# A change to a kernel

A Trainium2 kernel in raw Bass for eight cores. Each change is traced through the code before it is run; then its result is given, and at the end why.

## The inputs

From the reference program:

~~~python
D_MODEL = 1024
BATCH = 2
SEQ = 8192
DEPTH = 2
N_META = 16
CONV_WIDTH = 3
N_HEADS = 16
HEAD_DIM = 64
N_KV_HEADS = 4
Q_PER_KV = N_HEADS // N_KV_HEADS
WINDOW = 128
BLOCK = 128
ROPE_THETA = 10000.0
N_GROUPS = 4
EXPERTS_PER_GROUP = 8
N_EXPERTS = N_GROUPS * EXPERTS_PER_GROUP
TOP_K = 2
D_EXPERT = 256
N_A_LAYERS = DEPTH // 2
N_B_LAYERS = DEPTH - N_A_LAYERS
NORM_EPS = 1e-5
NEG_INF = -1e30
kernel_name = "yoco_shortconv_swa_sink_hier_moe"
def setup_inputs(seed: int = 0) -> dict:
    key = jax.random.key(seed)
    ks = jax.random.split(key, 21)
    D, F, E, G = D_MODEL, D_EXPERT, N_EXPERTS, N_GROUPS
    nrm = lambda k, s, sc: jax.random.normal(k, s, jnp.float32) * sc
    gain = lambda k, s: 1.0 + 0.02 * jax.random.normal(k, s, jnp.float32)
    return {
        "x": nrm(ks[0], (BATCH, SEQ, D), 1.0),
        "meta_tokens": nrm(ks[1], (N_META, D), 1.0),
        "conv_norm_g": gain(ks[2], (N_A_LAYERS, D)),
        "conv_w_in": nrm(ks[3], (N_A_LAYERS, D, 3 * D), D ** -0.5),
        "conv_w": nrm(ks[4], (N_A_LAYERS, CONV_WIDTH, D), CONV_WIDTH ** -0.5),
        "conv_w_out": nrm(ks[5], (N_A_LAYERS, D, D), D ** -0.5),
        "kv_norm_g": gain(ks[6], (D,)),
        "w_kv": nrm(ks[7], (D, 2 * N_KV_HEADS * HEAD_DIM), D ** -0.5),
        "attn_norm_g": gain(ks[8], (N_B_LAYERS, D)),
        "w_q": nrm(ks[9], (N_B_LAYERS, D, N_HEADS * HEAD_DIM), D ** -0.5),
        "w_o": nrm(ks[10], (N_B_LAYERS, N_HEADS * HEAD_DIM, D), (N_HEADS * HEAD_DIM) ** -0.5),
        "sinks": nrm(ks[11], (N_B_LAYERS, N_HEADS), 0.5),
        "ffn_norm_g": gain(ks[12], (DEPTH, D)),
        "router_group_w": nrm(ks[13], (DEPTH, D, G), D ** -0.5),
        "router_group_b": nrm(ks[14], (DEPTH, G), 0.01),
        "router_expert_w": nrm(ks[15], (DEPTH, D, E), D ** -0.5),
        "router_expert_b": nrm(ks[16], (DEPTH, E), 0.01),
        "w_gate": nrm(ks[17], (DEPTH, E, D, F), D ** -0.5),
        "w_up": nrm(ks[18], (DEPTH, E, D, F), D ** -0.5),
        "w_down": nrm(ks[19], (DEPTH, E, F, D), F ** -0.5),
        "final_norm_g": gain(ks[20], (D,)),
    }
~~~

## The kernel

This version passes the check below. Parts that the changes do not touch are left out, as marked.

~~~python
import numpy as np
from contextlib import ExitStack
import concourse.bass as bass
import concourse.mybir as mybir
from concourse.bass_utils import run_bass_kernel_spmd
F32 = mybir.dt.float32
BF16 = mybir.dt.bfloat16
ALU = mybir.AluOpType
AF = mybir.ActivationFunctionType
AX = mybir.AxisListType
D = 1024
NCH = 8
SEQ = 8192
NMETA = 16
HALO = 130
OWN = 2048
TT = HALO + OWN
NKV = TT - 2
NKB = NKV // 128
NE = 32
EPS = 1e-5
TW = 256
SAME_ENGINE_SYNC = True
CAP = 160
OVROWS = 2048
NSLOT = 32 * CAP + 16 * OVROWS
I32 = mybir.dt.int32
U16 = mybir.dt.uint16
def n_overflow(T):
    top = -(-(T - CAP) // 128)
    best = 0
    for k in range(1, 33):
        if k * (CAP + 1) > 2 * T:
            break
        best = max(best, min(k + (2 * T - k * (CAP + 1)) // 128, k * top))
    return best
CST = {}
NCST = 0
for _k, _n in (("base", 32), ("rest", 32), ("delta", 32), ("turn", 32), ("w4", 4), ("w32", 32), ("thr", 16), ("j", 40), ("i32", 32), ("one32", 32),
# ... lines 40 to 45 stand in the diff
L1_TILES = [(HALO + TW * k, TW) for k in range(OWN // TW)]
def tile_idx(t0):
    return 0 if t0 < HALO else 1 + (t0 - HALO) // TW
class Buf:
    __slots__ = ("name", "w", "r")
    def __init__(self, name):
        self.name = name
        self.w = None
        self.r = {}
class Tracker:
    def __init__(self, nc, es, same_engine_sync=True):
        self.nc = nc
        self.eng = {"pe": nc.tensor, "act": nc.scalar, "dve": nc.vector, "pool": nc.gpsimd, "sp": nc.sync}
        self.sem = {k: es.enter_context(nc.semaphore("s_" + k)) for k in ("pe", "act", "dve", "pool")}
        self.tick = {k: 0 for k in self.sem}
        self.waited = {}
        self.dsem = {}
        self.es = es
        self.same = same_engine_sync
        self.nwait = 0
        self.bounds = {}
    def bound(self, n):
        if n not in self.bounds:
            self.bounds[n] = self.nc.gpsimd.to_reg(n)
        return self.bounds[n]
# ... lines 71 to 93 left out
    def op(self, eng, fn, reads=(), writes=()):
        self.deps(eng, reads, writes)
        ins = fn(self.eng[eng])
        self.tick[eng] += 1
        t = self.tick[eng]
        ins.then_inc(self.sem[eng], 1)
        for b in reads:
            b.r[eng] = t
        for b in writes:
            b.w = (eng, t)
            b.r = {}
        return t
    def new_dsem(self, name):
        if name not in self.dsem:
            self.dsem[name] = [self.es.enter_context(self.nc.semaphore("d_" + name)), 0]
    def dma(self, queue, dsem, items):
        self.new_dsem(dsem)
        for (_, _, reads, writes) in items:
            self.deps(queue, reads, writes)
        sem = self.dsem[dsem][0]
        for (o, i, _, _) in items:
            self.eng[queue].dma_start(out=o, in_=i).then_inc(sem, 16)
            self.dsem[dsem][1] += 16
        cnt = self.dsem[dsem][1]
        for (_, _, reads, writes) in items:
            for b in reads:
                b.r[dsem] = cnt
            for b in writes:
                b.w = (dsem, cnt)
                b.r = {}
    def idma(self, dsem, items):
        self.new_dsem(dsem)
        for (_, _, _, _, _, reads, writes) in items:
# ... lines 127 to 135 left out
        for (_, _, _, _, _, reads, writes) in items:
# ... lines 137 to 141 left out
    def barrier(self, skip=()):
        for cons in ("pe", "act", "dve", "pool", "sp"):
# ... lines 144 to 149 left out
    def final_wait(self, dsems):
        for dn in dsems:
            s, cnt = self.dsem[dn]
            self._wait("sp", dn, cnt)
def build_program(debug=None):
    nc = bass.Bass("TRN2", target_bir_lowering=False)
    def din(name, shape, dt=F32):
        return nc.dram_tensor(name, list(shape), dt, kind="ExternalInput").ap()
    xT = din("xT", [D, TT])
    gains_d = din("gains", [128, 6, 8])
    ident_d = din("ident", [128, 128])
    w_in_d = din("w_in", [8, 128, 3 * D])
    cw_d = din("cw", [128, 8, 3])
    w_out_d = din("w_out", [D, D])
    wk_d = din("wk", [128, 2048])
    wv_d = din("wv", [128, 2048])
    wq_d = din("wq", [128, 8192])
    wo_d = din("wo", [128, 8192])
    sinkrow_d = din("sinkrow", [4, 512])
    vsink_d = din("vsink", [128, 128])
    mask_d = din("mask", [128, 256])
    cos_d = din("cos", [128, NKV])
    sin_d = din("sin", [128, NKV])
    kbias_d = din("kbias", [128, NKB])
    wr_d = din("wr", [2, D, 36])
    rb_d = din("rb", [2, 128, 36])
    wcat_d = [din("wcat%d" % l, [NE * 128, 6144]) for l in range(2)]
    cst_d = din("cst", [128, NCST])
# ... lines 178 to 183 stand in the diff
        tr = Tracker(nc, es, same_engine_sync=SAME_ENGINE_SYNC)
        _cnt = [0]
        def sb(stack, name, shape, dt):
            _cnt[0] += 1
            return stack.enter_context(nc.sbuf_tensor("sb%d_%s" % (_cnt[0], name), list(shape), dt))
        h = sb(es, "h", [128, NCH, TT], F32)
        hB = [Buf("h%d" % i) for i in range(9)]
        gains = sb(es, "gains_sb", [128, 6, 8], F32)
        ident = sb(es, "ident_sb", [128, 128], F32)
        onesb = sb(es, "onesb", [128, 128], BF16)
        epsb = sb(es, "epsb", [128, 1], F32)
        cB = Buf("consts")
        ps = es.enter_context(nc.psum_tensor("psb", [128, 4096], F32))
        psum = [ps[:, 512 * i:512 * (i + 1)] for i in range(8)]
        PB = [Buf("ps%d" % i) for i in range(8)]
        def ph(bank, half, n=256, parts=128):
            return psum[bank][0:parts, half * 256: half * 256 + n]
        xT3 = xT.rearrange("(c p) t -> p c t", p=128)
        tr.dma("pool", "xTa", [(h[:, :, 0:HALO], xT3[:, :, 0:HALO], (), hB[0:1])])
        tr.dma("sp", "init", [
            (gains[:], gains_d[:], (), [cB]),
            (ident[:], ident_d[:], (), [cB]),
        ])
        cst = sb(es, "cst_sb", [128, NCST], F32)
        identb = sb(es, "identb", [128, 128], BF16)
        triu = sb(es, "triu", [128, 128], BF16)
        ones1 = sb(es, "ones1", [128, 128], BF16)
        slot = [sb(es, "slot%d" % i, [128, NKB, 2], I32) for i in range(2)]
        slotw = [sb(es, "slotw%d" % i, [128, NKB, 2], F32) for i in range(2)]
        cnt = [sb(es, "cnt%d" % i, [128, 32], F32) for i in range(2)]
        slB = [Buf("slot%d" % i) for i in range(2)]
        cntB = [Buf("cnt%d" % i) for i in range(2)]
        xsB = [Buf("xs%d" % i) for i in range(4)]
        ysB = []
# ... lines 218 to 223 stand in the diff
            return arB[a // 1024:-(-b // 1024)]
        def slotB(p):
            return AR(p * 6144, (p + 1) * 6144)
        flat = arena[:, :, :].rearrange("p a b -> p (a b)")
        o_rx = [sb(es, "o_rx%d" % i, [128, NOV[i]], I32) for i in range(2)]
        o_rw = [sb(es, "o_rw%d" % i, [128, NOV[i]], I32) for i in range(2)]
        ovB = [Buf("ovf%d" % i) for i in range(2)]
        tr.dma("sp", "init", [(cst[:], cst_d[:], (), [cB])])
        def cc(k):
            a, n = CST[k]
            return cst[:, a:a + n]
        c_base, c_rest, c_delta, c_turn, c_w4, c_w32, c_thr, c_j, c_i32, c_one32, c_p = [
            cc(k) for k in ("base", "rest", "delta", "turn", "w4", "w32", "thr", "j", "i32", "one32", "p")]
        tr.op("dve", lambda e: e.tensor_copy(out=identb[:], in_=ident[:]), reads=[cB], writes=[cB])
        tr.op("dve", lambda e: e.tensor_copy(out=triu[:], in_=cc("triu")), reads=[cB], writes=[cB])
        tr.op("dve", lambda e: e.memset(ones1[:], 1.0), writes=[cB])
        tr.op("dve", lambda e: e.memset(onesb[:], 1.0 / D), writes=[cB])
        tr.op("dve", lambda e: e.memset(epsb[:], EPS), writes=[cB])
        def rmsnorm_stages(st, t0, n, gi, out_fn, xnB, scratch):
            sq, sqB, rstd, tB = scratch
            hb = hB[tile_idx(t0)]
            bank = st["ss"]
            def SQ(lo_, hi_):
                for c in range(lo_, hi_):
# ... lines 248 to 250 left out
            def SS(lo_, hi_):
                for c in range(lo_, hi_):
                    k = c % len(sq)
                    tr.op("pe", lambda e: e.matmul(ph(bank, 0, n), lhsT=onesb[:], rhs=sq[k][:, :n],
                                                   start=(c == 0), stop=(c == NCH - 1)),
                          reads=[sqB[k], cB], writes=[PB[bank]])
            def RS():
                tr.op("act", lambda e: e.activation(out=rstd[:, :n], in_=ph(bank, 0, n), func=AF.Ln,
                                                    bias=epsb[:, 0:1], scale=1.0),
                      reads=[cB], writes=[tB, PB[bank]])
                tr.op("act", lambda e: e.activation(out=rstd[:, :n], in_=rstd[:, :n], func=AF.Exp, scale=-0.5),
                      reads=[], writes=[tB])
            def XN():
                for c in range(NCH):
                    tr.op("dve", lambda e: e.scalar_tensor_tensor(out=out_fn(c), in0=h[:, c, t0:t0 + n],
                                                                  scalar=gains[:, gi, c:c + 1], in1=rstd[:, :n],
                                                                  op0=ALU.mult, op1=ALU.mult),
                          reads=[hb, tB, cB], writes=[xnB])
            return [lambda: SQ(0, 4), lambda: SS(0, 4), lambda: SQ(4, 8), lambda: (SS(4, 8), RS()), XN]
        def rmsnorm(st, t0, n, gi, out_fn, xnB, scratch):
            for f_ in rmsnorm_stages(st, t0, n, gi, out_fn, xnB, scratch):
                f_()
        def norm_scratch(stack, k=4):
            sq = [sb(stack, "sq%d" % i, [128, TW], BF16) for i in range(k)]
            sqB = [Buf("sq%d" % i) for i in range(k)]
            rstd = sb(stack, "rstd", [128, TW], F32)
            return (sq, sqB, rstd, Buf("nrm"))
        def wload(dst, src, wbuf):
            return [(dst[:, c, :], src[c * 128:(c + 1) * 128, :], (), [wbuf]) for c in range(NCH)]
        def dump_h():
# ... lines 281 to 290 stand in the diff
                cw = sb(st_, "cw", [128, 8, 3], F32)
                wB = Buf("convw")
                wB2 = Buf("convw2")
                def wcol(j, c, part):
                    a = (c * 3 + part) * 128
                    return arena[:, j // 2, (j % 2) * 3072 + a:(j % 2) * 3072 + a + 128]
                tr.dma("sp", "cwl", [(cw[:], cw_d[:], (), [wB])])
                wjB = [Buf("w_in%d" % j) for j in range(8)]
                for j in range(8):
                    if j == 1:
                        tr.dma("pool", "xTb0", [(h[:, :, HALO:HALO + TW], xT3[:, :, HALO:HALO + TW], (), hB[1:2])])
                    tr.dma("pool", "wA%d" % j, [(arena[:, j // 2, (j % 2) * 3072:(j % 2) * 3072 + 3072], w_in_d[j], (), [wjB[j]])])
                def load_xt(k):
                    tr.dma("pool", "xTb%d" % k, [(h[:, :, HALO + TW * k:HALO + TW * (k + 1)], xT3[:, :, HALO + TW * k:HALO + TW * (k + 1)],
                                                  (), [hB[1 + k]])])
                load_xt(1)
                tr.dma("pool", "wAo", wload(w_out, w_out_d, wB2))
                for k in range(2, OWN // TW):
# ... lines 309 to 314 stand in the diff
                ns = norm_scratch(st_)
                xn = [sb(st_, "xnA%d" % i, [128, NCH, TW], BF16) for i in range(2)]
                xnB = [Buf("xnA%d" % i) for i in range(2)]
                gcs = [sb(st_, "gcs%d" % i, [128, TW], F32) for i in range(2)]
                gcB = [Buf("gcs%d" % i) for i in range(2)]
                u = sb(st_, "u", [128, NCH, TW + 2], F32)
                uB = [Buf("u%d" % j) for j in range(NCH)]
                cv = [sb(st_, "cv_%d" % i, [128, TW], F32) for i in range(4)]
                gbs = [sb(st_, "gbs_%d" % i, [128, TW], F32) for i in range(4)]
                cvB = [Buf("cv_%d" % i) for i in range(4)]
                gbB = [Buf("gbs_%d" % i) for i in range(4)]
                y = [sb(st_, "y%d" % i, [128, NCH, TW], BF16) for i in range(2)]
                yB = [Buf("y%d" % i) for i in range(2)]
                tr.op("dve", lambda e: e.memset(u[:, :, 0:2], 0.0), writes=uB)
                S = dispatch_setup(st_, 0, L0_MOE_TILES, 1)
                psA = {"ss": 6}
                tiles = L0_CONV_TILES
                NT = len(tiles)
                def NORM(ti):
                    t0, n = tiles[ti]
                    return rmsnorm_stages(psA, t0, n, 0, lambda c: xn[ti % 2][:, c, :n], xnB[ti % 2], ns)
                def J_pe(ti, j):
                    t0, n = tiles[ti]
                    p2 = ti % 2
                    bA, bB = 2 * (j % 2), 2 * (j % 2) + 1
                    for part, (bank, half) in enumerate(((bA, 0), (bA, 1), (bB, 0))):
                        for c in range(NCH):
                            tr.op("pe", lambda e: e.matmul(ph(bank, half, n), lhsT=wcol(j, c, part), rhs=xn[p2][:, c, :n],
                                                           start=(c == 0), stop=(c == NCH - 1)),
                                  reads=[wjB[j], xnB[p2]] + AR(3072 * j, 3072 * j + 3072), writes=[PB[bank]])
# ... lines 345 to 377 left out
                def WOUT(ti, jos):
# ... lines 379 to 381 left out
                    for jo in jos:
                        bank = 4 + jo % 2
                        for c in range(NCH):
                            tr.op("pe", lambda e: e.matmul(ph(bank, 0, n), lhsT=w_out[:, c, jo * 128:(jo + 1) * 128],
                                                           rhs=y[p2][:, c, :n], start=(c == 0), stop=(c == NCH - 1)),
                                  reads=[wB2, yB[p2]], writes=[PB[bank]])
                        tr.op("dve", lambda e: e.tensor_tensor(out=h[:, jo, t0:t0 + n], in0=ph(bank, 0, n),
                                                               in1=h[:, jo, t0:t0 + n], op=ALU.add),
                              reads=[hb], writes=[hb, PB[bank]])
# ... lines 391 to 393 left out
                seq = [(ti, j) for ti in range(NT) for j in range(NCH)]
                plan = {}
                for d in range(NT):
                    k0 = 8 * (d + 1)
                    plan.setdefault(k0 + 3, []).append(lambda d=d: WOUT(d, range(0, 4)))
                    plan.setdefault(k0 + 4, []).append(lambda d=d: WOUT(d, range(4, 8)))
                    for i, f_ in enumerate(dispatch(0, d, S, 7, 7)):
                        plan.setdefault(k0 + 5 + i, []).append((i, f_))
                def lagged(k, fn, lag):
                    if 0 <= k - lag < len(seq):
                        fn(*seq[k - lag])
                nst = None
                last = max(plan)
                for k in range(last + 1):
                    if k < len(seq):
                        ti, j = seq[k]
                        if j == 0:
                            nst = NORM(ti + 1) if ti + 1 < NT else None
                        J_pe(ti, j)
                        E1(ti, j)
                    lagged(k, E2, 1)
                    lagged(k, E3, 2)
                    lagged(k, E4, 3)
                    if k < len(seq) and nst is not None and j in slot_:
                        nst[slot_[j]]()
                    todo = plan.get(k, [])
                    for f_ in [f for f in todo if not isinstance(f, tuple)]:
# ... lines 421 to 426 stand in the diff
                overflow_setup(st_, 0, S, u[:].rearrange("p c x -> p (c x)"), uB)
                tr.barrier(skip=WE)
        def dispatch_setup(st_, l, tiles, gi, ns=None, x32=None, nxr=4):
            NB = sum(n // 128 for (_, n) in tiles)
            S = {}
            S["tiles"], S["gi"], S["NB"] = tiles, gi, NB
            S["wr"] = sb(st_, "wr", [128, NCH, 36], F32)
            S["rb"] = sb(st_, "rb", [128, 36], F32)
            S["rB"] = Buf("routerw")
            tr.dma("sp", "wr%d" % l, [
                (S["wr"][:], wr_d[l].rearrange("(c p) f -> p c f", p=128), (), [S["rB"]]),
                (S["rb"][:], rb_d[l], (), [S["rB"]]),
            ])
            S["ns"] = norm_scratch(st_) if ns is None else ns
            S["xn32"], S["xn32B"] = (sb(st_, "xn32", [128, NCH, TW], F32)[:, :, :], Buf("xn32")) if x32 is None else x32
            S["nxr"] = nxr
            S["xnb"] = sb(st_, "xnb", [128, NCH, TW], BF16)
            S["xnbB"] = Buf("xnb")
            S["lgT"] = sb(st_, "lgT", [36, TW], F32)
            S["lgTB"] = Buf("lgT")
            S["xr"] = [sb(st_, "xr%d" % i, [128, D], BF16) for i in range(nxr)]
            S["xrB"] = [Buf("xr%d" % i) for i in range(nxr)]
            for k, w in (("lg", 36), ("gmax", 1), ("gm", 4), ("gsh", 4), ("gsum", 1), ("em", 32), ("sel1", 32),
                         ("sel2", 32), ("v1", 1), ("v2", 1), ("tm", 1), ("dv", 1), ("den", 1), ("val", 32),
                         ("tt", 32), ("pos", 32)):
# ... lines 452 to 458 left out
        def dispatch(l, ti, S, b_ss, b_rt):
# ... lines 460 to 511 left out
            def PICK_group(gl, el):
# ... lines 513 to 515 left out
                A(lambda e: e.activation(out=T("gsh"), in_=T("gsh"), func=AF.Exp))
# ... lines 517 to 533 left out
            def PICK_sum():
                V(lambda e: e.tensor_tensor(out=S["selb"][:, 0:nb, :], in0=T("sel1"), in1=T("sel2"), op=ALU.add))
                V(lambda e: e.tensor_tensor(out=T("dv"), in0=T("v2"), in1=T("v1"), op=ALU.subtract))
                A(lambda e: e.activation(out=T("dv"), in_=T("dv"), func=AF.Exp))
# ... lines 538 to 599 left out
        def overflow_setup(st_, l, S, spare=None, spareB=()):
# ... lines 601 to 645 left out
        def phase_moe(l, tiles, gi, final_gi=None, routed=False):
            with ExitStack() as st_:
# ... lines 648 to 651 left out
                w = [arena[:, i, :] for i in range(NW)]
                wB = [slotB(i) for i in range(NW)]
                wo1 = sb(st_, "wov", [128, 6144], BF16)
                wo = [arena[:, 3, :], wo1[:, :]]
                woB = [slotB(3), [Buf("wov")]]
# ... lines 657 to 665 left out
                if not routed:
                    with ExitStack() as s2:
# ... lines 668 to 672 left out
                        tr.barrier(skip=WE)
                O = {"rx": o_rx[l], "rw": o_rw[l], "B": ovB[l]}
                with ExitStack() as s2:
# ... lines 676 to 694 left out
                    def load_x(e):
                        p = e % 3
                        if e % 4 == 0:
                            g, q = e // 4, (e // 4) % 2
                            tr.dma("sp", "xh%d" % q, [(xh[q][:].bitcast(U16), xs[4096 + g * 128:4096 + (g + 1) * 128, :], xsB, [xhB[q]])])
                        tr.dma("sp", "xg%d" % p, [(xg[p][:].bitcast(U16), xs[e * 128:(e + 1) * 128, :], xsB, [xgB[p]])])
# ... lines 701 to 703 left out
                    def load_wo(j):
                        p = j % 2
                        tr.idma("wo%d" % p, [(wo[p], O["rw"][:, j:j + 1], wcat_d[l][:], False, NE * 128 - 1, [O["B"]], woB[p])])
# ... lines 707 to 712 left out
                    seq = []
                    done = 0
                    for e in range(NE):
                        seq.append(("m", e))
                        want = (e * J + NE - 2) // (NE - 1) if e else 0
                        while done < min(want, J):
                            seq.append(("o", done))
                            done += 1
                    def of(k):
                        kind, i = seq[k]
# ... lines 723 to 739 left out
                    def XT(k):
                        kind, i = seq[k]
# ... lines 742 to 757 left out
                    def GU(k):
                        i, n, w_, wB_, x_, xB_ = of(k)
                        s = k % 2
                        for q in range(4):
                            bank = 2 + q // 2
                            f = q % 2
                            for c in range(NCH):
                                col = (q // 2) * 2048 + c * 256 + f * 128
                                tr.op("pe", lambda e: e.matmul(ps[:, bank * 512 + f * n:bank * 512 + (f + 1) * n],
                                                               lhsT=w_[:, col:col + 128], rhs=x_[:, c, 0:n],
                                                               start=(c == 0), stop=(c == NCH - 1)),
                                      reads=wB_ + [xB_], writes=[PB[bank]])
                        v = lambda bank: ps[:, bank * 512:bank * 512 + 2 * n].rearrange("p (f x) -> p f x", f=2)
# ... lines 771 to 774 left out
                    def DN(k):
                        kind, i = seq[k]
# ... lines 777 to 779 left out
                        for (a, b, bank) in parts:
                            for f in range(2):
                                for half in range(2):
                                    col = 4096 + f * 1024 + half * 512
                                    tr.op("pe", lambda e: e.matmul(ps[0:b - a, (bank + half) * 512:(bank + half + 1) * 512],
                                                                   lhsT=hd[s][:, f, a:b], rhs=w_[:, col:col + 512],
                                                                   start=(f == 0), stop=(f == 1)),
                                          reads=wB_ + [hdB[s]], writes=[PB[bank + half]])
                        y2 = lambda bank, m: ps[0:m, bank * 512:bank * 512 + 1024]
                        p = i % 2
                        if kind == "m":
# ... lines 791 to 793 left out
                            tr.dma("sp", "ym%d" % p, [(ys[i * 128:(i + 1) * 128, :], ym[p][:].bitcast(I32), [ymB[p]], [ynew()])])
                            tr.dma("sp", "yh%d" % p, [(ys[4096 + i * T2:4096 + (i + 1) * T2, :], yh[p][:].bitcast(I32), [yhB[p]],
# ... lines 796 to 805 left out
                    K = len(seq)
# ... lines 807 to 815 left out
                    if l == 0:
                        tr.dma("pool", "wk", [(flat[:, 16384:18432], wk_d[:], (), AR(16384, 18432))])
                        tr.dma("pool", "wv", [(flat[:, 18432:20480], wv_d[:], (), AR(18432, 20480))])
# ... lines 819 to 821 left out
                with ExitStack() as s2:
# ... lines 823 to 827 left out
                    zB = [Buf("z%d" % i) for i in range(2)]
# ... lines 829 to 833 left out
                    def COMBINE(b):
# ... lines 835 to 837 left out
                        tr.op("act", lambda e: e.activation(out=z[q][:], in_=y1[p][:], func=AF.Copy, scale=slotw[l][:, b, 0:1]),
                              reads=[y1B[p], slB[l]], writes=[zB[q]])
                        tr.op("dve", lambda e: e.scalar_tensor_tensor(out=z[q][:], in0=y2[p][:], scalar=slotw[l][:, b, 1:2], in1=z[q][:],
                                                                      op0=ALU.mult, op1=ALU.add),
                              reads=[y2B[p], slB[l]], writes=[zB[q]])
                        for hf in range(2):
                            bank = 2 * q + hf
                            for c4 in range(4):
                                c = hf * 4 + c4
                                tr.op("pe", lambda e: e.transpose(out=ps[:, bank * 512 + c4 * 128:bank * 512 + (c4 + 1) * 128],
                                                                  in_=z[q][:, c * 128:(c + 1) * 128], identity=ident[:]),
                                      reads=[zB[q], cB], writes=[PB[bank]])
                            tr.op("dve", lambda e: e.tensor_tensor(
                                out=h[:, hf * 4:hf * 4 + 4, tb:tb + 128],
                                in0=ps[:, bank * 512:bank * 512 + 512].rearrange("p (c x) -> p c x", c=4),
                                in1=h[:, hf * 4:hf * 4 + 4, tb:tb + 128], op=ALU.add),
                                reads=[hb], writes=[hb, PB[bank]])
                    if final_gi is not None:
# ... lines 856 to 859 left out
                        def FINAL(ti):
# ... lines 861 to 863 left out
                            tr.dma("sp", "out%d" % p2, [(o3[:, :, t0 - HALO:t0 - HALO + n], fob[p2][:, :, :n], [fobB[p2]], ())])
# ... lines 865 to 867 left out
                        if b + 2 < NB:
                            GATHER(b + 2)
                        COMBINE(b)
                        if final_gi is not None and b % 2 == 1 and b >= 3:
                            FINAL((b - 3) // 2)
                    if final_gi is not None:
                        FINAL(len(tiles) - 1)
                        tr.final_wait(["out0", "out1"])
                    tr.barrier()
        def phase_stream():
            with ExitStack() as st_:
                tiles = L0_MOE_TILES
                NT = len(tiles)
                R = 6
                wq3 = flat[:, 0:8192].rearrange("p (c d) -> p c d", c=NCH)
                wo3 = flat[:, 8192:16384].rearrange("p (c d) -> p c d", c=NCH)
                wk3 = flat[:, 16384:18432].rearrange("p (c d) -> p c d", c=NCH)
                wv3 = flat[:, 18432:20480].rearrange("p (c d) -> p c d", c=NCH)
                wqB, woB_, wkB, wvB = AR(0, 8192), AR(8192, 16384), AR(16384, 18432), AR(18432, 20480)
                x32 = flat[:, 20480:24576].bitcast(F32).rearrange("p (c x) -> p c x", c=NCH)
                x32B = Buf("x32")
                y1 = [sb(st_, "y1_%d" % i, [128, D], F32) for i in range(2)]
                y2 = [sb(st_, "y2_%d" % i, [128, D], F32) for i in range(2)]
                y1B = [Buf("y1_%d" % i) for i in range(2)]
                y2B = [Buf("y2_%d" % i) for i in range(2)]
# ... lines 893 to 899 stand in the diff
                blks = [t0 + b0 for (t0, n) in tiles for b0 in range(0, n, 128)]
                b_of = [sum(n // 128 for (_, n) in tiles[:ti]) for ti in range(NT)]
                NB = len(blks)
                def GATHER(b):
                    if b >= NB:
                        return
                    p = b % 2
                    tr.idma("ya%d" % p, [(y1[p][:].bitcast(I32), slot[0][:, b, 0:1], ys[:], False, NSLOT - 1, ysB + [slB[0]], [y1B[p]])])
                    tr.idma("yb%d" % p, [(y2[p][:].bitcast(I32), slot[0][:, b, 1:2], ys[:], False, NSLOT - 1, ysB + [slB[0]], [y2B[p]])])
                def load_cs(ti):
                    if ti >= NT:
                        return
                    t0, n = tiles[ti]
# ... lines 913 to 920 stand in the diff
                load_cs(1)
                tr.dma("pool", "tab", [(vsink[:], vsink_d[:], (), [tabB]), (mask[:], mask_d[:], (), [tabB])])
                tr.dma("pool", "wq", [(flat[:, 4096 * i:4096 * i + 4096], wq_d[:, 4096 * i:4096 * i + 4096], (), AR(4096 * i, 4096 * i + 4096))
                                      for i in range(2)])
# ... lines 925 to 936 stand in the diff
                KB_ = [Buf("K%d" % i) for i in range(R)]
                VB_ = [Buf("V%d" % i) for i in range(R)]
                ns = norm_scratch(st_, NCH)
                xk = sb(st_, "xk", [128, NCH, TW], BF16)
                xq = sb(st_, "xq", [128, NCH, TW], BF16)
                xkB, xqB = Buf("xk"), Buf("xq")
                rt_ = [sb(st_, "rp%d" % i, [128, TW], F32) for i in range(4)]
                rtB = [Buf("rp%d" % i) for i in range(4)]
                QA = [sb(st_, "QA%d" % i, [128, 4, TW], BF16) for i in range(2)]
                QB = [sb(st_, "QB%d" % i, [128, 4, TW], BF16) for i in range(2)]
                QB_ = [Buf("Q%d" % i) for i in range(2)]
                OT = [sb(st_, "OT%d" % i, [128, NCH, TW], BF16) for i in range(2)]
                OB = [Buf("OT%d" % i) for i in range(2)]
                PT = [sb(st_, "PT%d" % i, [128, 1024], BF16) for i in range(2)]
                PTB = [Buf("PT%d" % i) for i in range(2)]
                rden = sb(st_, "rden", [64, 512], F32)
                rdB = Buf("rden")
                S = dispatch_setup(st_, 1, L1_TILES, 4, ns=ns, x32=(x32, x32B), nxr=3)
                ring = lambda kb: (kb + 1) % R
                def ZMIX(b):
                    p = b % 2
                    tr.op("act", lambda e: e.activation(out=y1[p][:], in_=y1[p][:], func=AF.Copy, scale=slotw[0][:, b, 0:1]),
                          reads=[slB[0]], writes=[y1B[p]])
                    tr.op("dve", lambda e: e.scalar_tensor_tensor(out=y1[p][:], in0=y2[p][:], scalar=slotw[0][:, b, 1:2], in1=y1[p][:],
                                                                  op0=ALU.mult, op1=ALU.add),
                          reads=[y2B[p], slB[0]], writes=[y1B[p]])
                def ZADD(b, hf):
# ... lines 964 to 966 left out
                    for c4 in range(4):
                        c = hf * 4 + c4
# ... lines 969 to 971 left out
                    tr.op("dve", lambda e: e.tensor_tensor(
                        out=h[:, hf * 4:hf * 4 + 4, tb:tb + 128], in0=psum[6][:, :].rearrange("p (c x) -> p c x", c=4),
                        in1=h[:, hf * 4:hf * 4 + 4, tb:tb + 128], op=ALU.add),
                        reads=[hb], writes=[hb, PB[6]])
                    if hf == 1:
                        GATHER(b + 2)
                def norms(ti):
# ... lines 979 to 981 left out
                    def XH(hf):
                        cs_ = slice(hf * 4, hf * 4 + 4)
# ... lines 984 to 986 left out
                        for gi, dst, dB in ((2, xk, xkB), (3, xq, xqB)):
                            if gi == 3 and ti == 0:
                                continue
                            for c in range(hf * 4, hf * 4 + 4):
# ... lines 991 to 1019 left out
                def VPROJ(ti):
                    t0, n = tiles[ti]
                    for b in range(n // 128):
                        kb = (t0 - 2) // 128 + b
                        r = ring(kb)
                        for c in range(NCH):
                            tr.op("pe", lambda e: e.matmul(ph(4, b, 256), lhsT=xk[:, c, 128 * b:128 * b + 128], rhs=wv3[:, c, :],
                                                           start=(c == 0), stop=(c == NCH - 1)),
                                  reads=wvB + [xkB], writes=[PB[4]])
                        tr.op("act", lambda e: e.activation(out=Vx[:, r, :, 0:64], in_=ph(4, b, 256).rearrange("p (g d) -> p g d", g=4),
                                                            func=AF.Copy, scale=kvalid[:, kb:kb + 1]),
                              reads=[tabB], writes=[VB_[r], PB[4]])
                        tr.op("act", lambda e: e.activation(out=Vx[:, r, :, 64:128], func=AF.Copy, scale=kvalid[:, kb:kb + 1],
                                                            in_=ones1[:, 0:64].unsqueeze(1).to_broadcast([128, 4, 64])),
                              reads=[tabB, cB], writes=[VB_[r]])
# ... lines 1035 to 1041 left out
                def SC(ti, ui):
                    t0, n = tiles[ti]
                    q, qb, g = ti % 2, ui // 4, ui % 4
                    gs = slice(32 * g, 32 * g + 32)
                    cur = (t0 - 2) // 128 + qb
                    for kbi, kb in enumerate((cur - 1, cur)):
                        r = ring(kb)
                        o = psum[kbi][:, :].rearrange("p (i x) -> p i x", i=4)
                        for K_, Q_ in ((KA, QA), (KB, QB)):
                            tr.op("pe", lambda e: e.matmul(o, lhsT=K_[gs, r * 128:r * 128 + 128], rhs=Q_[q][gs, :, 128 * qb:128 * qb + 128],
                                                           start=(K_ is KA), stop=False),
                                  reads=[KB_[r], QB_[q]], writes=[PB[kbi]])
                        tr.op("pe", lambda e: e.matmul(o, lhsT=identb[:], stop=True, start=False,
                                                       rhs=mask[:, kbi * 128:kbi * 128 + 128].unsqueeze(1).to_broadcast([128, 4, 128])),
                              reads=[tabB, cB], writes=[PB[kbi]])
                    tr.op("act", lambda e: e.activation(out=PT[ui % 2][:], in_=ps[:, 0:1024], func=AF.Exp, scale=0.125),
                          reads=[], writes=[PTB[ui % 2], PB[0], PB[1]])
                def PV(ti, ui):
                    t0, n = tiles[ti]
                    qb, g = ui // 4, ui % 4
                    cur = (t0 - 2) // 128 + qb
                    bank = 2 + ui % 2
                    for kbi, kb in enumerate((cur - 1, cur)):
                        r = ring(kb)
                        tr.op("pe", lambda e: e.matmul(psum[bank][:, :], lhsT=Vx[:, r, g, :], rhs=PT[ui % 2][:, kbi * 512:kbi * 512 + 512],
                                                       start=(kbi == 0), stop=False),
# ... lines 1068 to 1074 stand in the diff
                          reads=[], writes=[rdB])
                    for half in range(2):
                        tr.op("dve", lambda e: e.tensor_tensor(
                            out=OT[ti % 2][64 * half:64 * half + 64, 2 * g:2 * g + 2, 128 * qb:128 * qb + 128],
                            in0=psum[bank][0:64, half * 256:(half + 1) * 256].rearrange("p (a b) -> p a b", a=2),
                            in1=rden[:, half * 256:(half + 1) * 256].rearrange("p (a b) -> p a b", a=2), op=ALU.mult),
                            reads=[rdB], writes=[OB[ti % 2], PB[bank]])
                def OPROJ(ti, jo):
                    t0, n = tiles[ti]
                    hb = hB[tile_idx(t0)]
                    half = jo % 2
                    for c in range(NCH):
                        tr.op("pe", lambda e: e.matmul(ph(5, half, n), lhsT=wo3[:, c, jo * 128:(jo + 1) * 128], rhs=OT[ti % 2][:, c, :n],
                                                       start=(c == 0), stop=(c == NCH - 1)),
                              reads=woB_ + [OB[ti % 2]], writes=[PB[5]])
                    tr.op("dve", lambda e: e.tensor_tensor(out=h[:, jo, t0:t0 + n], in0=ph(5, half, n), in1=h[:, jo, t0:t0 + n], op=ALU.add),
                          reads=[hb], writes=[hb, PB[5]])
                plan = {}
                def at(k, pr, fn):
# ... lines 1094 to 1100 stand in the diff
                        at(k0 + 2 * b + 1, 4, lambda bb=bb: ZADD(bb, 0))
                        at(k0 + 2 * b + 2, 3.9, lambda bb=bb: ZADD(bb, 1))
# ... lines 1103 to 1109 stand in the diff
                        at(k0 + 10 + i, 2, lambda ti=ti, i=i: QPROJ(ti, i))
                    for ui in range(8):
                        at(k0 + 15 + ui, 0, lambda ti=ti, ui=ui: SC(ti, ui))
                        at(k0 + 16 + ui, 1, lambda ti=ti, ui=ui: PV(ti, ui))
                    for jo in range(NCH):
                        at(k0 + 24 + jo, 3, lambda ti=ti, jo=jo: OPROJ(ti, jo))
                    if ti == NT - 1:
                        at(k0 + 32, 9, lambda: [load_w(1, e) for e in range(3)])
                    for i, f_ in enumerate(dispatch(1, ti - 1, S, 7, 7)):
                        at(k0 + 32 + i, 6, f_)
# ... lines 1120 to 1125 stand in the diff
            with ExitStack() as st_:
                ns = norm_scratch(st_)
                ob = [sb(st_, "ob%d" % i, [128, NCH, TW], F32) for i in range(2)]
                obB = [Buf("ob%d" % i) for i in range(2)]
                psE = {"ss": 3}
                o3 = outT.rearrange("(c p) t -> p c t", p=128)
                for ti, (t0, n) in enumerate(L1_TILES):
                    p2 = ti % 2
                    rmsnorm(psE, t0, n, 5, lambda c: ob[p2][:, c, :n], obB[p2], ns)
                    tr.dma("sp", "out%d" % p2, [(o3[:, :, t0 - HALO:t0 - HALO + n], ob[p2][:, :, :n], [obB[p2]], ())])
                tr.final_wait(["out0", "out1"])
        stages = [("init", lambda: None), ("conv", phase_conv), ("moe0", lambda: phase_moe(0, L0_MOE_TILES, 1, routed=True)), ("stream", phase_stream),
                  ("moe1", lambda: phase_moe(1, L1_TILES, 4, final_gi=(None if debug else 5), routed=True))]
        done = False
        for name, fn in stages:
            fn()
            if debug == name:
                dump_h()
                done = True
                break
        if not done:
            if debug:
                phase_final()
                dump_h()
        else:
            with ExitStack() as st_:
                z = sb(st_, "zz", [128, NCH, TW], F32)
                zB = Buf("zz")
                tr.op("dve", lambda e: e.memset(z[:], 0.0), writes=[zB])
                o3 = outT.rearrange("(c p) t -> p c t", p=128)
                tr.dma("sp", "outz", [(o3[:, :, k * TW:(k + 1) * TW], z[:], [zB], ()) for k in range(OWN // TW)])
# ... lines 1157 to 1165 left out
def prep_shared(inp):
# ... lines 1167 to 1177 left out
    half = lambda hf: np.concatenate([g * 64 + hf * 32 + np.arange(32) for g in range(4)])
    S["wk"] = lay(wk[:, np.concatenate([half(0), half(1)])])
    S["wv"] = lay(wv)
    qa = np.concatenate([np.concatenate([(4 * g + i) * 64 + hf * 32 + np.arange(32) for g in range(4)])
                         for i in range(4) for hf in range(2)])
# ... lines 1183 to 1257 left out
~~~

## The check

Each version is built for the chip and then run in the instruction-level simulator with its race detector on. The run must end, and the outputs must be finite and agree with the reference within bounds. A version can fail by a data race, a semaphore race, a deadlock, NaN or inf, wrong values, a read of memory that it has not written, or a refusal by the build. The simulator fills memory that was never written with NaN and refuses most reads of bytes that still belong to an earlier tile.

## Change 1, to the kernel above

~~~diff
--- before.py
+++ after.py
@@ -40,6 +40,7 @@
                ("p", 1), ("triu", 128)):
     CST[_k] = (NCST, _n)
     NCST += _n
+STAGED = [e for e in range(32) if e % 3 != 2]
 NOV = [n_overflow(TT - 2), n_overflow(OWN)]
 L0_CONV_TILES = [(0, 130)] + [(HALO + TW * k, TW) for k in range(OWN // TW)]
 L0_MOE_TILES = [(2, 128)] + [(HALO + TW * k, TW) for k in range(OWN // TW)]
@@ -178,6 +179,7 @@
     outT = nc.dram_tensor("outT", [D, OWN], F32, kind="ExternalOutput").ap()
     xs = nc.dram_tensor("xs", [NSLOT, D], U16).ap()
     ys = nc.dram_tensor("ys", [NSLOT, D], I32).ap()
+    wst = nc.dram_tensor("wst", [len(STAGED) * 128, 6144], BF16).ap()
     if debug:
         dbg_h = nc.dram_tensor("dbg_h", [D, TT], F32, kind="ExternalOutput").ap()
     with ExitStack() as es:
@@ -218,6 +220,8 @@
         def ynew():
             ysB.append(Buf("ys%d" % len(ysB)))
             return ysB[-1]
+        esrow = sb(es, "esrow", [128, 512], BF16)
+        esB = Buf("esrow")
         arena = sb(es, "arena", [128, 4, 6144], BF16)
         arB = [Buf("arena%d" % i) for i in range(24)]
         def AR(a, b):
@@ -281,10 +285,26 @@
             tr.barrier()
             tr.dma("sp", "dbg", [(dbg_h.rearrange("(c p) t -> p c t", p=128), h[:, :, :], hB, ())])
             tr.final_wait(["dbg"])
+        wstB = [Buf("wst%d" % i) for i in range(2 * len(STAGED))]
+        stB = [Buf("stq%d" % i) for i in range(4)]
+        def stage(l, i):
+            k, hf = i // 2, i % 2
+            e = STAGED[k]
+            tr.dma("pool", "st%d" % (i % 4), [(wst[k * 128:(k + 1) * 128, hf * 3072:(hf + 1) * 3072],
+                                               wcat_d[l][e * 128:(e + 1) * 128, hf * 3072:(hf + 1) * 3072], (), [wstB[i], stB[i % 4]])])
+        def stage_upto(l, n):
+            while staged[l] < min(n, 2 * len(STAGED)):
+                stage(l, staged[l])
+                staged[l] += 1
+        staged = [0, 0]
         def load_w(l, e):
             p = e % 3
+            if e in STAGED:
+                k = STAGED.index(e)
+                tr.dma("sp", "wb%d" % p, [(arena[:, p, :], wst[k * 128:(k + 1) * 128, :], wstB[2 * k:2 * k + 2], slotB(p))])
+                return
             tr.dma("pool", "we%d" % p, [(arena[:, p, :], wcat_d[l][e * 128:(e + 1) * 128, :], (), slotB(p))])
-        WE = ("we0", "we1", "we2")
+        WE = ("wb0", "wb1", "we2")
         def phase_conv():
             with ExitStack() as st_:
                 w_out = sb(st_, "w_out", [128, NCH, D], BF16)
@@ -309,6 +329,11 @@
                     load_xt(k)
                 zrow = sb(st_, "zrow", [128, D], BF16)
                 zB = Buf("zrow")
+                es32 = zrow[:, :].bitcast(F32)
+                tr.dma("sp", "sink", [(es32[32 * g:32 * g + 1, :], sinkrow_d[g:g + 1, :], (), [zB]) for g in range(4)])
+                for g in range(4):
+                    tr.op("act", lambda e: e.activation(out=esrow[32 * g:32 * g + 1, :], in_=es32[32 * g:32 * g + 1, :], func=AF.Exp),
+                          reads=[zB], writes=[esB])
                 tr.op("dve", lambda e: e.memset(zrow[:], 0.0), writes=[zB])
                 tr.dma("pool", "zero", [(xs[0:32 * CAP, :].rearrange("(a p) d -> p a d", p=128),
                                        zrow[:].bitcast(U16).unsqueeze(1).to_broadcast([128, 32 * CAP // 128, D]), [zB], xsB)])
@@ -421,6 +446,8 @@
                         f_()
                     for _, f_ in sorted([f for f in todo if isinstance(f, tuple)], key=lambda f: -f[0]):
                         f_()
+                    if k < len(seq) and k >= 10:
+                        stage_upto(0, (k - 9) * 44 // 60)
                     if k == len(seq) - 1:
                         for e in range(3):
                             load_w(0, e)
@@ -893,7 +920,6 @@
                 cs = [sb(st_, "cs%d" % i, [128, 2, TW], BF16) for i in range(2)]
                 csB = [Buf("cs%d" % i) for i in range(2)]
                 kvalid = sb(st_, "kvalid", [128, NKB], F32)
-                esrow = sb(st_, "esrow", [128, 512], BF16)
                 vsink = sb(st_, "vsink", [128, 128], BF16)
                 mask = sb(st_, "mask", [128, 256], BF16)
                 tabB = Buf("tables")
@@ -913,8 +939,6 @@
                     p = ti % 2
                     tr.dma("pool", "cs%d" % p, [(cs[p][:, 0, :n], cos_d[:, t0 - 2:t0 - 2 + n], (), [csB[p]]),
                                                 (cs[p][:, 1, :n], sin_d[:, t0 - 2:t0 - 2 + n], (), [csB[p]])])
-                e32B = Buf("esrow32")
-                es32 = sb(st_, "es32", [128, 128], F32)
                 GATHER(0)
                 GATHER(1)
                 load_cs(0)
@@ -925,12 +949,6 @@
                 tr.dma("pool", "wo", [(flat[:, 8192 + 4096 * i:12288 + 4096 * i], wo_d[:, 4096 * i:4096 * i + 4096], (),
                                        AR(8192 + 4096 * i, 12288 + 4096 * i)) for i in range(2)])
                 tr.dma("sp", "tab2", [(kvalid[:], kbias_d[:], (), [tabB])])
-                for i in range(4):
-                    tr.dma("sp", "tab3", [(es32[32 * g:32 * g + 1, :], sinkrow_d[g:g + 1, 128 * i:128 * i + 128], (), [e32B])
-                                          for g in range(4)])
-                    for g in range(4):
-                        tr.op("act", lambda e: e.activation(out=esrow[32 * g:32 * g + 1, 128 * i:128 * i + 128],
-                                                            in_=es32[32 * g:32 * g + 1, :], func=AF.Exp), reads=[e32B], writes=[tabB])
                 KA = sb(st_, "KA", [128, R * 128], BF16)
                 KB = sb(st_, "KB", [128, R * 128], BF16)
                 Vx = sb(st_, "Vx", [128, R, 4, 128], BF16)
@@ -1068,7 +1086,7 @@
                               reads=[VB_[r], PTB[ui % 2]], writes=[PB[bank]])
                     tr.op("pe", lambda e: e.matmul(psum[bank][:, :], lhsT=vsink[32 * g:32 * g + 1, :], rhs=esrow[32 * g:32 * g + 1, :],
                                                    start=False, stop=True),
-                          reads=[tabB], writes=[PB[bank]])
+                          reads=[tabB, esB], writes=[PB[bank]])
                     tr.op("act", lambda e: e.activation(out=rden[:, :], in_=psum[bank][64:128, :], func=AF.Ln),
                           reads=[], writes=[rdB, PB[bank]])
                     tr.op("act", lambda e: e.activation(out=rden[:, :], in_=rden[:, :], func=AF.Exp, scale=-1.0),
@@ -1094,7 +1112,7 @@
                     plan.setdefault(k, []).append((pr, len(plan.get(k, [])), fn))
                 P = 8
                 for ti in range(NT):
-                    k0 = P * ti
+                    k0 = P * ti - (4 if ti else 0)
                     for b in range(tiles[ti][1] // 128):
                         bb = b_of[ti] + b
                         at(k0 + 2 * b, 4, lambda bb=bb: ZMIX(bb))
@@ -1103,7 +1121,7 @@
                     for i, f_ in enumerate(norms(ti)):
                         at(k0 + 5 + i, 5, f_)
                     at(k0 + 9, 2, lambda ti=ti: KPROJ(ti))
-                    at(k0 + 14, 2, lambda ti=ti: VPROJ(ti))
+                    at(k0 + (14 if ti else 10), 2, lambda ti=ti: VPROJ(ti))
                     if ti == 0:
                         continue
                     for i in range(4):
@@ -1120,6 +1138,8 @@
                 for k in range(max(plan) + 1):
                     for _, _, f_ in sorted(plan.get(k, []), key=lambda f: f[:2]):
                         f_()
+                    if k >= 6:
+                        stage_upto(1, (k - 5) * 44 // 80)
                 overflow_setup(st_, 1, S, xk[:].rearrange("p c x -> p (c x)").bitcast(F32), [xkB])
                 tr.barrier(skip=WE)
         def phase_final():
~~~

### Trace

1. Hunks in order.
 - `STAGED` is a list of experts.
 - `wst` is a BF16 DRAM tensor.
 - `esrow`/`esB` become global.
 - `stage`, `stage_upto` and `staged` are new, with semaphores `st0..3`. `load_w` gets an SP branch with semaphores `wb0/wb1`. `WE` is renamed.
 - In conv, `es32` becomes a view of `zrow`, with four SP DMAs on `sink` and four ACT Exps.
 - The conv loop calls `stage_upto(0, ...)`.
 - In stream, local `esrow`, `es32` and the `tab3` block go. The PV matmul reads `esB`.
 - `k0` drops by 4 for ti > 0, VPROJ(0) moves to 10, and `stage_upto(1, ...)` is called.

2. Indices of `STAGED`. `e % 3 != 2` drops 2, 5, ..., 29, which is 10 experts, leaving 22 and 44 halves. `wst` has 22*128 = 2816 rows. Half i=43 gives k=21, hf=1: rows 2688:2816, columns 3072:6144, in range. Expert 31 is k=21, p=1. Staged experts have p 0 or 1, unstaged ones p 2, so the semaphores used are exactly `wb0`, `wb1`, `we2`, which `WE` names.

3. Legality. `wcat_d` is F32 and `wst` BF16, so stage casts. The Trainium skill's DMA page ties a cast during DMA to the GpSimd queue, and stage uses `"pool"`. The SP load is BF16 to BF16, with no cast. This closes.

4. Can a wait on `st0..3` be met by another DMA's increments? Stage i writes `stB[i % 4]`, so stage i+4 must wait for stage i's count on Pool before it is issued. Stage 0 brings st0 to 16; stage 4 is issued only after 16 and brings it to 32; stage 40 ends at 176. Never are two in flight on one semaphore. The waiting body of `deps` is left out; its use for WAW in passing code, such as `cB` written twice on `init`, is what this rests on.

5. Is every half staged before it is read? In conv `seq` has 9*8 = 72 entries. k=10 gives 44//60 = 0; k=40 gives 31*44//60 = 22; k=69 gives 60*44//60 = 44. `load_w(0, 0..2)` comes at k=71. The SP load reads `wstB[2k:2k+2]`, whose writers are st counts for both halves. In stream the last tile has k0 = 60, `load_w(1, e)` falls at 92, and 44 is reached at k=85 (80*44//80). Both layers close with slack.

6. Layer 1 overwrites `wst`. The layer 0 loads leave `wb0`/`wb1` in `wstB[..].r`, and stage names those buffers as writes. `phase_moe` also ends in a barrier. No unordered overwrite.

7. Arena slots under SP. `load_w` still names `slotB(p)` as written, so the conv matmuls reading `AR(3072*j, ...)` hold it back; at stream k=92 the last OPROJ was emitted at 91. Could SP waiting on PE close a cycle? Each wait names an instruction emitted earlier, and queues run in emission order, so the earliest unfinished instruction can always proceed. The added Pool waits in stage likewise name earlier DMAs. No deadlock.

8. `es32` over `zrow`. [128,1024] BF16 is 2048 bytes, or 512 F32, matching `sinkrow` rows of 512. The four DMAs write rows 0, 32, 64, 96 under `zB`. ACT reads the same rows with `reads=[zB]`, waiting for 64 on `sink`. The memset writes `zB` after ACT's read entry, so it waits for all four Exps, and the `zero` DMA reads after the memset. Only the four rows of `esrow` are written, and the matmul reads only `esrow[32*g:32*g+1, :]` with `esB`. Closed.

9. Removed block. The ACT writes to `tabB` went with it. Now `tab` on Pool writes `tabB` first, then `tab2` on SP writes it after a WAW wait on `tab`. A reader waiting for `tab2` therefore has `vsink` and `mask` as well. The chain holds without ACT.

10. Space. Conv gains esrow, 1024 bytes. Printed globals: h 69696, arena 49152, cst 1652, small tables about 3000. Conv: w_out 16384, xn 8192, u 8256, y 8192, other tiles about 15500, dispatch about 27900. The sum is about 209000 with esrow, against about 212992 usable. Stream held about the same total before, with its local `esrow` and `es32`, and passed; conv's new peak is under 1 KiB above it. The unseen dispatch tiles (lines 452 to 458) are largely common to both, but the total cannot be completed. It likely fits.

11. The shifted plan. Tile 0 has norms at 5 onward, KPROJ at 9, VPROJ at 10. Tile 1 (k0=4) has ZMIX 4 and 6, ZADD 5 to 8, norms at 9 onward, KPROJ 13, QPROJ 14 to 17, VPROJ 18, SC 19 to 26. Tile 2 has k0=12: spacing 8 again. Does norms(1) overwrite `xk` before VPROJ(0) reads it? VPROJ(0) has priority 2 at 10, ahead of norms(1)'s second entry at priority 5. The first entry, at 9, follows KPROJ(0); were it an XH it would precede its own norm sums. Closed.

12. Does ZADD(1), in bank 6 at k=5 to 8, cut into norms(0)'s accumulation at 5 to 8? The tracker orders accesses but does not protect an open sum. The norm's bank and stage grouping lie in left-out lines. `norm_scratch(st_, NCH)` gives eight `sq` tiles, which lets all squares precede one run of eight matmuls, and norms must finish by k=8, before KPROJ at 9. Nothing printed shows a split sum in bank 6.

13. Gathers and rings. ZADD(0,1) at 2 issues GATHER(2), ZADD(1,1) at 6 (priority 3.9) GATHER(3) ahead of ZMIX(2). Slot p=0 is mixed at 6, after its gather. K slots: tile 0 uses r=1, tile 1 r=2,3; six slots leave room.

14. Forecast: no printed line gives a failure. The riskiest new access is the SP load of `wst`, closed by `wstB[2 * k:2 * k + 2]`; the leftover doubt is bank 6 in step 12, then space in conv. A pass is expected.

Verdict before the run: it passes the check (chance of passing: 77 in 100).

### Result

The version passed the check. It also gave the right result on a Trainium2 chip.

## Why change 1 passed

A near version failed with a semaphore race:

~~~text
SemaphoreRace: SP (I-5441) waits for semaphore $127 d_st0 >= 16, which can be met by Pool (I-781) (incremented it to 16) and also by Pool (I-1583) (incremented it to 48): on hardware the wait may pass after either.
~~~

From that version to this one:

~~~diff
--- before.py
+++ after.py
@@ -287,9 +287,10 @@
             tr.final_wait(["dbg"])
         wstB = [Buf("wst%d" % i) for i in range(2 * len(STAGED))]
+        stB = [Buf("stq%d" % i) for i in range(4)]
         def stage(l, i):
             k, hf = i // 2, i % 2
             e = STAGED[k]
             tr.dma("pool", "st%d" % (i % 4), [(wst[k * 128:(k + 1) * 128, hf * 3072:(hf + 1) * 3072],
-                                               wcat_d[l][e * 128:(e + 1) * 128, hf * 3072:(hf + 1) * 3072], (), [wstB[i]])])
+                                               wcat_d[l][e * 128:(e + 1) * 128, hf * 3072:(hf + 1) * 3072], (), [wstB[i], stB[i % 4]])])
         def stage_upto(l, n):
             while staged[l] < min(n, 2 * len(STAGED)):
~~~

The easiest place to break was the reuse of four semaphores `st0..3` by 44 staging DMAs per layer. A DMA adds to its semaphore in pieces, up to 16, and the Trainium skill's DMA page warns that two DMAs in flight on one semaphore let a wait pass before the earlier one has landed. The added `stB[i % 4]` in the write list closes this: stage i+4 writes the same buffer as stage i, so Pool must see stage i's count before it issues stage i+4.

The near version wrote `[wstB[i]]` only. Its halves shared `st%d` with no common buffer, so nothing held the later DMA back. The message shows the result: the SP wait for `d_st0 >= 16`, which belongs to the `load_w` of expert 0, the only SP reader of `wstB[0]`, could be met by I-781, which brought it to 16, or by I-1583, which brought it to 48. The rule comes from the message and that page; the two changed lines are the whole difference.

The data path holds too: `load_w` reads `wstB[2 * k:2 * k + 2]`, and all 44 halves are emitted by k=69 in conv and k=85 in stream, before the loads at 71 and 92.

The trace in hindsight. The forecast was right. Step 4 decided it: it asked the near version's question and closed it with `stB[i % 4]`. Its "ends at 176" is right for layer 0: stages 0, 4, ..., 40 are 11 increments of 16; layer 1 continues to 352.

Step 13 is right in "K slots: tile 0 uses r=1, tile 1 r=2,3": with `(kb + 1) % R`, tile 0 has kb=0 and r=1, tile 1 has kb=1,2 and r=2,3.

Steps 4, 10 and 12 rested on left-out lines: the body of `deps`, the dispatch tiles and the norm's bank. The pass settles the space doubt of step 10, and in the simulator and one chip run the bank 6 doubt of step 12.

To carry over. When many DMAs rotate over a few semaphores in a change that adds a staging stream, check for each waited count that every later DMA on that semaphore is ordered after the increments the wait counted, for example through a buffer both write, or after the wait itself.
